# A change to a kernel

A Trainium2 kernel in Tile. Each change is traced through the code before it is run; then its result is given, and at the end why.

## The inputs

From the reference program:

~~~python
D_MODEL = 1024
BATCH = 1
SEQ = 2048
DEPTH = 1
N_MIXERS = 2
POOL_EXPAND = 2
D_POOL = POOL_EXPAND * D_MODEL
POOL_WINDOWS = (2, 4, 8, 16)
N_POOL_GROUPS = len(POOL_WINDOWS)
POOL_GROUP = D_POOL // N_POOL_GROUPS
HEAD_DIM = 64
N_HEADS = D_MODEL // HEAD_DIM
N_KV = 4
HPG = N_HEADS // N_KV
D_ATT = N_HEADS * HEAD_DIM
D_KV = N_KV * HEAD_DIM
N_BRANCH = 3
CMP_BLOCK = 32
CMP_STRIDE = 16
CMP_HIDDEN = 4 * HEAD_DIM
SEL_BLOCK = 64
SEL_TOPN = 8
WINDOW = 256
Q_BLOCK = 64
NSA_SPLITS = (D_ATT, D_KV, D_KV, D_KV, D_KV, D_KV, D_KV, D_ATT, N_BRANCH * N_HEADS)
NSA_VALUE_SLOTS = (2, 4, 6)
D_NSA_IN = sum(NSA_SPLITS)
N_POOL_LAYERS = (DEPTH + N_MIXERS - 1) // N_MIXERS
N_NSA_LAYERS = DEPTH // N_MIXERS
DN_ALPHA = (2.0 * DEPTH) ** 0.25
DN_BETA = (8.0 * DEPTH) ** -0.25
LN_EPS = 1e-5
NEG_INF = -1e30
FORCE_SCORE = 1e9
kernel_name = 'hybrid_pool_nsa_deepnorm'
_drawn_inputs = setup_inputs
def setup_inputs(seed: int = 0) -> dict:
    key = jax.random.key(seed)
    k = jax.random.split(key, 16)
    nA, nB = N_POOL_LAYERS, N_NSA_LAYERS
    def nrm(kk, shape, scale):
        return jax.random.normal(kk, shape, jnp.float32) * scale
    pool_col = jnp.asarray(np.concatenate([np.full(D_POOL, DN_BETA), np.ones(D_POOL)]), dtype=jnp.float32)
    nsa_col = jnp.asarray(np.concatenate([np.full(n, DN_BETA if s in NSA_VALUE_SLOTS else 1.0)
                                          for s, n in enumerate(NSA_SPLITS)]), dtype=jnp.float32)
    return {
        'x': nrm(k[0], (BATCH, SEQ, D_MODEL), 1.0),
        'ln_g': 1.0 + nrm(k[1], (DEPTH, D_MODEL), 0.02),
        'ln_b': nrm(k[2], (DEPTH, D_MODEL), 0.02),
        'pool_w_in': nrm(k[3], (nA, D_MODEL, 2 * D_POOL), D_MODEL ** -0.5) * pool_col,
        'pool_w_grp': nrm(k[4], (nA, N_POOL_GROUPS, POOL_GROUP, POOL_GROUP), POOL_GROUP ** -0.5),
        'pool_scale': 1.0 + nrm(k[5], (nA, D_POOL), 0.02),
        'pool_w_out': nrm(k[6], (nA, D_POOL, D_MODEL), D_POOL ** -0.5 * DN_BETA),
        'nsa_w_in': nrm(k[7], (nB, D_MODEL, D_NSA_IN), D_MODEL ** -0.5) * nsa_col,
        'nsa_cmp_pos_k': nrm(k[8], (nB, CMP_BLOCK, HEAD_DIM), 0.02),
        'nsa_cmp_w1_k': nrm(k[9], (nB, CMP_BLOCK * HEAD_DIM, CMP_HIDDEN), (CMP_BLOCK * HEAD_DIM) ** -0.5),
        'nsa_cmp_w2_k': nrm(k[10], (nB, CMP_HIDDEN, HEAD_DIM), CMP_HIDDEN ** -0.5),
        'nsa_cmp_pos_v': nrm(k[11], (nB, CMP_BLOCK, HEAD_DIM), 0.02),
        'nsa_cmp_w1_v': nrm(k[12], (nB, CMP_BLOCK * HEAD_DIM, CMP_HIDDEN), (CMP_BLOCK * HEAD_DIM) ** -0.5),
        'nsa_cmp_w2_v': nrm(k[13], (nB, CMP_HIDDEN, HEAD_DIM), CMP_HIDDEN ** -0.5),
        'nsa_w_out': nrm(k[14], (nB, D_ATT, D_MODEL), D_ATT ** -0.5 * DN_BETA),
    }
def setup_inputs(seed=0):
    import zlib
    import numpy as np
    out = dict(_drawn_inputs(seed))
    spreads = {}
    factors = {'ln_b': 2.781, 'pool_scale': 8.0}
    for name, (base, spread) in spreads.items():
        noise = np.random.default_rng([zlib.crc32(name.encode()), seed]).standard_normal(out[name].shape)
        drawn = base * np.exp(spread * noise) if base else spread * noise
        out[name] = __import__('jax').numpy.asarray(drawn.astype(out[name].dtype))
    for name, factor in factors.items():
        out[name] = (out[name] * factor).astype(out[name].dtype)
    return out
~~~

## The kernel

This version passes the check below.

~~~python
from contextlib import ExitStack
import concourse.bass as bass
import concourse.tile as tile
from concourse import mybir
from concourse._compat import with_exitstack
F32 = mybir.dt.float32
F32R = mybir.dt.float32r
AF = mybir.ActivationFunctionType
OP = mybir.AluOpType
P = 128
S = 2048
D = 1024
DP = 2048
NG = 4
GC = DP // NG
WINDOWS = (2, 4, 8, 16)
ALPHA = 2.0 ** 0.25
EPS = 1e-5
HS = S // 2
KD = D // P
KC = GC // P
NT = DP // P
NP = NT // 2
B = 512
Q = B // 2
OFF = 16
WARM = 19
ORDER = (4, 5, 6, 7, 2, 3, 0, 1)
RIGHT = ((0, "v"), (1, "v"), (4, "z"), (4, "v"), (5, "z"), (5, "v"), (6, "z"), (6, "v"))
W2 = 5
RAW = 6
SCRATCH = 1024
A_SLOT = (0, 1, 6, 2, 3, 4, 5)
class Cell:
    def __init__(self, buf=None):
        self.buf, self.w, self.r = buf, [], []
class Buf:
    def __init__(self, ring, index):
        self.ring, self.index, self.cells, self.users, self.tile = ring, index, {}, [], None
    def __getitem__(self, key):
        if key not in self.cells:
            self.cells[key] = Cell(self)
        return self.cells[key]
class Ring:
    def __init__(self, plan, n, make):
        self.plan, self.n, self.make, self.bufs, self.made = plan, n, make, [], 0
    def take(self, make=None):
        b = Buf(self, len(self.bufs))
        b.make = make or self.make
        b.gate = Op(None, 0, None)
        b.gate.before = [o.gate for o in self.bufs[-1:]]
        if b.index >= self.n:
            b.gate.before += self.bufs[b.index - self.n].users
        b.gate.n = len(self.plan.ops)
        self.plan.ops.append(b.gate)
        self.bufs.append(b)
        return b
class Op:
    def __init__(self, eng, cost, run, size=0):
        self.eng, self.cost, self.run, self.size = eng, cost, run, size
        self.deps, self.succ, self.bufs, self.start, self.before = set(), [], [], None, []
DVE_FIX, DVE_COL = 0.155, 1.04e-3
ACT_FIX, ACT_COL = 0.21, 0.84e-3
MM3 = 0.68
ISSUE = 0.42
RATE = 0.33
LANDING = 2.0
AHEAD = 3.0
SEEN = {"PE": 0.35, "ACT": 0.15, "DVE": 0.15, "POOL": 0.25}
WAIT = 0.15
class Plan:
    def __init__(self):
        self.ops = []
    def add(self, eng, cost, run, R=(), W=(), size=0):
        op = Op(eng, cost, run, size)
        deps = set()
        for c in R:
            deps.update(c.w)
        for c in W:
            deps.update(c.w)
            deps.update(c.r)
        for c in (*R, *W):
            b = c.buf
            if b is not None and b not in op.bufs:
                op.bufs.append(b)
                op.before.append(b.gate)
                if b.index >= b.ring.n:
                    deps.update(b.ring.bufs[b.index - b.ring.n].users)
        for c in R:
            c.r.append(op)
        for c in W:
            c.w, c.r = [op], []
        for b in op.bufs:
            b.users.append(op)
        deps.discard(op)
        op.deps = {d for d in deps if not (d.eng == "PE" and eng == "PE")}
        op.n = len(self.ops)
        self.ops.append(op)
        return op
    def record(self):
        t = 12.0
        for o in self.ops:
            for d in o.deps:
                d.succ.append(o)
            o.then = []
            if o.eng == "PE":
                o.due = t
                t += o.cost
        for o in self.ops:
            for d in o.before:
                d.then.append(o)
            o.then += o.succ
        for o in reversed(self.ops):
            late = min((s.due for s in o.then), default=t + 10 + 1e-3 * o.n)
            if o.eng is None:
                o.due = late
                continue
            gone = LANDING + o.size / RATE / 1e3 if o.size else SEEN[o.eng if isinstance(o.eng, str) else "DVE"]
            late -= o.cost + gone
            o.due = min(o.due, late) if o.eng == "PE" else late
        self.ops = [o for o in self.ops if o.eng is not None]
        engines = ("PE", "ACT", "DVE", "POOL", "SP")
        free = {e: 0.0 for e in engines}
        ready = {e: [] for e in engines}
        pe = [o for o in self.ops if o.eng == "PE"]
        at, bus, done = 0, 0.0, 0
        left = {o: len(o.deps) for o in self.ops}
        est = {o: 0.0 for o in self.ops}
        gone = set()
        for o in self.ops:
            if not o.deps and o.eng != "PE":
                for e in ((o.eng,) if isinstance(o.eng, str) else o.eng):
                    ready[e].append(o)
        def takes(o):
            for b in o.bufs:
                if b.tile is None:
                    for i in range(b.ring.made, b.index + 1):
                        if i >= b.ring.n and any(u.start is None for u in b.ring.bufs[i - b.ring.n].users):
                            return False
            return True
        while done < len(self.ops):
            best = None
            for e in engines:
                if e == "PE":
                    can = [pe[at]] if at < len(pe) and left[pe[at]] == 0 else []
                else:
                    can = ready[e]
                can = [o for o in can if takes(o)]
                if not can:
                    continue
                first = min(max(free[e], est[o], bus - AHEAD if o.size else 0.0) for o in can)
                o = min((o for o in can if est[o] <= first + WAIT), key=lambda o: (o.due, o.n))
                start = max(free[e], est[o])
                if o.size:
                    start = max(start, bus - AHEAD)
                if best is None or start < best[0]:
                    best = (start, e, o)
            assert best is not None, "nothing can run"
            start, e, o = best
            if e == "PE":
                at += 1
            else:
                for r in ((o.eng,) if isinstance(o.eng, str) else o.eng):
                    ready[r].remove(o)
            for b in o.bufs:
                while b.tile is None:
                    r = b.ring
                    r.bufs[r.made].tile = r.bufs[r.made].make()
                    r.made += 1
            if isinstance(o.eng, str):
                o.run()
            else:
                o.run(e)
            free[e] = end = start + o.cost
            o.start = start
            if o.size:
                bus = max(bus, end) + o.size / RATE / 1e3
                end = bus + LANDING
            else:
                end += SEEN[e]
            done += 1
            for s in o.succ:
                est[s] = max(est[s], end)
                left[s] -= 1
                if left[s] == 0 and s.eng != "PE":
                    for r in ((s.eng,) if isinstance(s.eng, str) else s.eng):
                        ready[r].append(s)
        return max(free.values())
@with_exitstack
def pool_mixer_kernel(ctx: ExitStack, tc, x, xT, wuT, wz, wg, scale, wo, ln_g, ln_b, out):
    nc = tc.nc
    plan = Plan()
    const = ctx.enter_context(tc.tile_pool(name="const", bufs=1))
    xp = ctx.enter_context(tc.tile_pool(name="xp", bufs=KD // 2))
    wp = ctx.enter_context(tc.tile_pool(name="wp", bufs=W2))
    rp = ctx.enter_context(tc.tile_pool(name="rp", bufs=RAW))
    zp = ctx.enter_context(tc.tile_pool(name="zp", bufs=2))
    vp = ctx.enter_context(tc.tile_pool(name="vp", bufs=1))
    np_ = ctx.enter_context(tc.tile_pool(name="np", bufs=2))
    sm = ctx.enter_context(tc.tile_pool(name="sm", bufs=4))
    ps = ctx.enter_context(tc.tile_pool(name="ps", bufs=8, space=bass.MemoryType.PSUM))
    dr = ctx.enter_context(tc.tile_pool(name="dr", bufs=1, space=bass.MemoryType.DRAM))
    halo = const.tile([P, NT, OFF], F32, name="halo")
    sc = const.tile([P, NT], F32, name="sc")
    inv = const.tile([P, OFF], F32, name="inv")
    mhalf = const.tile([P, 1], F32, name="mhalf")
    gain = const.tile([P, D], F32, name="gain")
    shift = const.tile([P, D], F32, name="shift")
    wv_d = [dr.tile([P, 2, KD, P], F32, name=f"wv{p}") for p in range(NP)]
    g_d = [[dr.tile([P, 7, B], F32, name=f"g{h}_{p}") for p in range(NP)] for h in range(2)]
    wt_d = [dr.tile([P, 4, B], F32, name=f"wt{k}") for k in range(NP)]
    banks = Ring(plan, 8, lambda: ps.tile([P, B], F32, name="acc"))
    raws = Ring(plan, RAW, lambda: rp.tile([P, 2, B], F32, name="raw"))
    w2s = Ring(plan, W2, lambda: wp.tile([P, 2, 2, B], F32R, name="w2"))
    zr = Ring(plan, 2, lambda: zp.tile([P, 2, HS], F32, name="z"))
    vr = Ring(plan, 1, lambda: vp.tile([P, 2, OFF + HS], F32, name="v"))
    nr = Ring(plan, 2, lambda: np_.tile([P, OFF + HS], F32, name="n"))
    xhs = Ring(plan, KD // 2, lambda: xp.tile([P, 7, B], F32R, name="xh"))
    xls = Ring(plan, KD // 2, lambda: xp.tile([P, 7, B], F32R, name="xl"))
    mvs = Ring(plan, 4, lambda: sm.tile([P, 2], F32, name="mv"))
    rstds = Ring(plan, 4, lambda: sm.tile([P, 1], F32, name="rstd"))
    statss = Ring(plan, 8, lambda: sm.tile([P, 2, 6], F32, name="stats", bufs=8))
    cells = {}
    def cell(*key):
        return cells.setdefault(key, Cell())
    def f32(ap):
        return ap.bitcast(F32)
    def dve(cols, run, R, W):
        return plan.add("DVE", DVE_FIX + DVE_COL * cols, run, R, W)
    def act(cols, run, R, W):
        return plan.add("ACT", ACT_FIX + ACT_COL * cols, run, R, W)
    def dma(kb, run, R, W):
        return plan.add("SP", ISSUE, run, R, W, size=kb)
    def split(cols, hi, lo, src, R, H, L):
        act(cols, lambda: nc.scalar.activation(hi(), src(), AF.Copy), R, H)
        dve(cols, lambda: nc.vector.tensor_sub(lo(), src(), f32(hi())), [*R, *H], L)
    def mm3(o, a, b, first, last, R, W):
        def run():
            (ah, al), (bh, bl), acc = a(), b(), o()
            nc.tensor.matmul(acc, ah, bh, start=first, stop=False, skip_group_check=True)
            nc.tensor.matmul(acc, ah, bl, start=False, stop=False, skip_group_check=True)
            nc.tensor.matmul(acc, al, bh, start=False, stop=last, skip_group_check=True)
        plan.add("PE", MM3, run, R, W)
    def sums(t, a11, a21, a12, a22, cols, C, T):
        dve(cols, lambda: nc.vector.scalar_tensor_tensor(t()[:, 0], a21(), -1.0, a22(), op0=OP.mult, op1=OP.subtract),
            [C[1], C[3]], [T[0]])
        dve(cols, lambda: nc.vector.scalar_tensor_tensor(t()[:, 1], t()[:, 0], -1.0, a11(),
                                                         op0=OP.mult, op1=OP.subtract), [T[0], C[0]], [T[1]])
        dve(cols, lambda: nc.vector.tensor_sub(t()[:, 2], a11(), a21()), [C[0], C[1]], [T[2]])
        dve(cols, lambda: nc.vector.tensor_sub(t()[:, 3], a12(), t()[:, 1]), [C[2], T[1]], [T[3]])
    accs, wgs = {}, {}
    def fold(g, c):
        if c == 0:
            accs[g] = [banks.take() for _ in range(KD)]
        acc = accs[g]
        if c % 2 == 0:
            rg, tg = raws.take(), w2s.take()
            wgs[g] = tg
            r0 = c * P
            fine = g == 0 and c == 0
            for i in range(2):
                dma(256, lambda i=i: nc.sync.dma_start(rg.tile[:, i], wg[g, r0 + i * P:r0 + (i + 1) * P, :]),
                    [], [rg[i]])
                if fine:
                    split(B, lambda i=i: tg.tile[:, 0, i], lambda i=i: tg.tile[:, 1, i], lambda i=i: rg.tile[:, i],
                          [rg[i]], [tg["h", i]], [tg["l", i]])
                if i == 0 and fine:
                    ru, tu = load_u(g, c)
            if not fine:
                split(2 * B, lambda: tg.tile[:, 0], lambda: tg.tile[:, 1], lambda: rg.tile, [rg[0], rg[1]],
                      [tg["h", 0], tg["h", 1]], [tg["l", 0], tg["l", 1]])
                ru, tu = load_u(g, c)
        else:
            ru, tu = load_u(g, c)
        tg, i = wgs[g], c % 2
        for m in range(KD):
            b = m // 4
            cols = slice((m % 4) * P, (m % 4 + 1) * P)
            mm3(lambda m=m: acc[m].tile,
                lambda b=b, cols=cols: (tu.tile[:, 0, b, cols], tu.tile[:, 1, b, cols]),
                lambda: (tg.tile[:, 0, i], tg.tile[:, 1, i]), c == 0, c == KC - 1,
                [tu["h", b], tu["l", b], tg["h", i], tg["l", i]], [acc[m]["d"]])
        if c < KC - 1:
            return
        for half in range(2):
            if g == NG - 1 and half == 1:
                e = vr.take(lambda: vp.tile([P, 2, 2, 4, P], F32, name="v"))
            else:
                e = zr.take(lambda: zp.tile([P, 2, 2, 4, P], F32, name="z"))
            for k in range(4):
                def ev(eng, k=k, e=e, half=half):
                    o = e.tile[:, :, :, k, :]
                    a = acc[half * 4 + k].tile.rearrange("p (q c i) -> p q c i", q=2, c=2)
                    if eng == "ACT":
                        nc.scalar.activation(o, a, AF.Copy)
                    else:
                        nc.vector.tensor_copy(o, a)
                plan.add(("ACT", "DVE"), 0.65, ev, [acc[half * 4 + k]["d"]], [e[k]])
            for q in range(2):
                p = 2 * g + q
                dma(512, lambda q=q, p=p, e=e, half=half: nc.sync.dma_start(wv_d[p][:, :, half * 4:half * 4 + 4, :],
                                                                            e.tile[:, q]),
                    [e[k] for k in range(4)], [cell("wv", p, half)])
    def load_u(g, c):
        ru, tu = raws.take(), w2s.take()
        r = g * GC + c * P
        fine = g == 0 and c == 0
        for b in range(2):
            dma(256, lambda b=b: nc.sync.dma_start(ru.tile[:, b], wuT[r:r + P, b * B:(b + 1) * B]), [], [ru[b]])
            if fine:
                split(B, lambda b=b: tu.tile[:, 0, b], lambda b=b: tu.tile[:, 1, b], lambda b=b: ru.tile[:, b],
                      [ru[b]], [tu["h", b]], [tu["l", b]])
        if not fine:
            split(2 * B, lambda: tu.tile[:, 0], lambda: tu.tile[:, 1], lambda: ru.tile, [ru[0], ru[1]],
                  [tu["h", 0], tu["h", 1]], [tu["l", 0], tu["l", 1]])
        return ru, tu
    xh, xl = {}, {}
    GROUP = (0, 1, 1, 3, 3, 3, 3)
    def x_job(h, k, half):
        ra, rs = nr.take(), nr.take()
        if half == 0:
            xh[h, k], xl[h, k] = xhs.take(), xls.take()
        H, L = xh[h, k], xl[h, k]
        cols = slice(half * Q, (half + 1) * Q)
        def blocks(b):
            return b.tile[:, :4 * Q].rearrange("p (a b) -> p a b", a=4)
        for a in range(2):
            kk = k + a * KD // 2
            src = xT[kk * P:(kk + 1) * P, h * HS:(h + 1) * HS].rearrange("p (a b) -> p a b", a=2)[:, :, cols]
            dma(256, lambda a=a, src=src: nc.sync.dma_start(blocks(ra)[:, 2 * a:2 * a + 2], src), [], [ra[a]])
        C = [ra[0], ra[0], ra[1], ra[1]]
        sums(lambda: blocks(rs), *[lambda i=i: blocks(ra)[:, i] for i in range(4)], Q, C, [rs[i] for i in range(4)])
        for to, frm, n, R in ((0, 0, 1, [ra[0]]), (1, 2, 2, [ra[1]]), (3, 0, 4, [rs[i] for i in range(4)])):
            src = rs if to == 3 else ra
            split(n * Q, lambda to=to, n=n: H.tile[:, to:to + n, cols], lambda to=to, n=n: L.tile[:, to:to + n, cols],
                  lambda src=src, frm=frm, n=n: blocks(src)[:, frm:frm + n], R, [H[to, half]], [L[to, half]])
    zs = {}
    def up(h, p, kind):
        e, o, t1, t2 = (raws.take() for _ in range(4))
        for c, b in enumerate((e, o)):
            if kind == "z":
                dma(512, lambda c=c, b=b: nc.sync.dma_start(b.tile.rearrange("p a b -> p (a b)"), wz[p, c]), [], [b["d"]])
            else:
                dma(512, lambda c=c, b=b: nc.sync.dma_start(b.tile.rearrange("p a b -> p (a b)"),
                                                            wv_d[p][:, c].rearrange("p k i -> p (k i)")),
                    [cell("wv", p, 0), cell("wv", p, 1)], [b["d"]])
        w = [w2s.take() for _ in range(4)]
        def sp(i, src, R, n=2):
            split(n * B, lambda: w[i].tile[:, 0, :n], lambda: w[i].tile[:, 1, :n], src, R, [w[i]["h"]], [w[i]["l"]])
        sp(0, lambda: e.tile, [e["d"]])
        dve(B, lambda: nc.vector.tensor_sub(t1.tile[:, 0], e.tile[:, 0], o.tile[:, 0]), [e["d"], o["d"]], [t1[0]])
        dve(B, lambda: nc.vector.tensor_add(t1.tile[:, 1], o.tile[:, 1], t1.tile[:, 0]), [o["d"], t1[0]], [t1[1]])
        sp(1, lambda: t1.tile, [t1[0], t1[1]])
        dve(B, lambda: nc.vector.tensor_sub(t2.tile[:, 0], o.tile[:, 1], o.tile[:, 0]), [o["d"]], [t2[0]])
        dve(B, lambda: nc.vector.tensor_sub(t2.tile[:, 1], e.tile[:, 1], t1.tile[:, 1]), [e["d"], t1[1]], [t2[1]])
        sp(2, lambda: t2.tile, [t2[0], t2[1]])
        sp(3, lambda: o.tile[:, 1:2], [o["d"]], 1)
        acc = {b: banks.take() for b in "YVX"}
        if kind == "z":
            zs[p] = me = zr.take()
            off = 0
        else:
            me = vr.take()
            off = OFF
            if h == 0:
                plan.add("POOL", 0.2, lambda: nc.gpsimd.memset(me.tile[:, :, :OFF], 0.0), [], [me["o"]])
            else:
                plan.add("POOL", 0.3, lambda: nc.gpsimd.tensor_copy(me.tile[:, :, :OFF], halo[:, 2 * p:2 * p + 2, :]),
                         [cell("halo", p)], [me["o"]])
        fin = AF.Silu if kind == "z" else AF.Copy
        def dest(c, half):
            return me.tile[:, c, off + half * B:off + (half + 1) * B]
        def product(j, b, i, n, start):
            slot = A_SLOT[j - 1]
            for k in range(4):
                cols = slice(k * P, (k + 1) * P)
                H, L = xh[h, k], xl[h, k]
                mm3(lambda: acc[b].tile, lambda cols=cols: (w[i].tile[:, 0, n, cols], w[i].tile[:, 1, n, cols]),
                    lambda H=H, L=L: (H.tile[:, slot], L.tile[:, slot]), start and k == 0, k == 3,
                    [w[i]["h"], w[i]["l"], *[X[GROUP[slot], q] for X in (H, L) for q in range(2)]], [acc[b]["d"]])
        def copy(c, half, b, func=AF.Copy):
            act(B, lambda: nc.scalar.activation(dest(c, half), acc[b].tile, func), [acc[b]["d"]], [me[c, half]])
        def add(c, half, b):
            dve(B, lambda: nc.vector.tensor_add(dest(c, half), dest(c, half), acc[b].tile),
                [acc[b]["d"], me[c, half]], [me[c, half]])
        product(1, "Y", 0, 0, True)
        act(B, lambda: nc.scalar.activation(acc["X"].tile, acc["Y"].tile, AF.Copy), [acc["Y"]["d"]], [acc["X"]["d"]])
        product(5, "V", 1, 0, True)
        copy(1, 1, "V")
        product(6, "X", 1, 1, False)
        copy(1, 0, "X")
        product(2, "Y", 0, 1, False)
        copy(0, 0, "Y", fin)
        product(7, "X", 2, 0, False)
        add(1, 1, "X")
        product(3, "V", 3, 0, False)
        add(1, 0, "V")
        product(4, "X", 2, 1, False)
        copy(0, 1, "X", fin)
        if kind == "z":
            act(2 * B, lambda: nc.scalar.activation(me.tile[:, 1], me.tile[:, 1], fin), [me[1, 0], me[1, 1]],
                [me[1, 0], me[1, 1]])
            return
        win = WINDOWS[p // 2]
        z = zs[p]
        if h == 0:
            plan.add("POOL", 0.3, lambda: nc.gpsimd.tensor_copy(halo[:, 2 * p:2 * p + 2, :], me.tile[:, :, HS:]),
                     [me[0, 1], me[1, 1]], [cell("halo", p)])
        for c in range(2):
            V = [me["o"], me[c, 0], me[c, 1]]
            t = 2 * p + c
            cur = None
            if win == 2:
                cur = n = nr.take()
                dve(HS, lambda n=n, c=c: nc.vector.tensor_sub(n.tile[:, OFF:], me.tile[:, c, OFF - 1:OFF + HS - 1],
                                                              me.tile[:, c, OFF:]), V, [n["d"]])
                if h == 0:
                    dve(1, lambda n=n: nc.vector.memset(n.tile[:, OFF:OFF + 1], 0.0), [n["d"]], [n["d"]])
            else:
                d = 1
                while d < win:
                    n = nr.take()
                    def shifted(n=n, s=cur, d=d, c=c):
                        a = me.tile[:, c] if s is None else s.tile
                        lo = OFF - (win - 2 * d)
                        nc.vector.tensor_add(n.tile[:, lo:], a[:, lo:], a[:, lo - d:OFF + HS - d])
                    dve(HS, shifted, V if cur is None else [cur["d"]], [n["d"]])
                    cur = n
                    d *= 2
                if h == 0:
                    dve(OFF, lambda n=n: nc.vector.scalar_tensor_tensor(
                        n.tile[:, OFF:OFF + win - 1], n.tile[:, OFF:OFF + win - 1], float(win), inv[:, :win - 1],
                        op0=OP.mult, op1=OP.mult), [n["d"], cell("inv")], [n["d"]])
                dve(HS, lambda n=n, c=c: nc.vector.scalar_tensor_tensor(
                    n.tile[:, OFF:], n.tile[:, OFF:], 1.0 / win, me.tile[:, c, OFF:], op0=OP.mult, op1=OP.subtract),
                    [n["d"], *V], [n["d"]])
            dve(HS * 1.04, lambda n=n, c=c, t=t: nc.vector.scalar_tensor_tensor(
                z.tile[:, c], n.tile[:, OFF:], sc[:, t:t + 1], z.tile[:, c], op0=OP.mult, op1=OP.mult),
                [n["d"], cell("sc"), z[c, 0], z[c, 1]], [z[c, 0], z[c, 1]])
        def t():
            return me.tile.rearrange("p a b -> p (a b)")[:, :4 * B].rearrange("p (a b) -> p a b", a=4)
        T = [me["t", i] for i in range(4)]
        for c in T:
            c.r = [u for k in ("o", (0, 0), (0, 1), (1, 0), (1, 1)) for u in (*me[k].r, *me[k].w)]
        sums(t, lambda: z.tile[:, 0, :B], lambda: z.tile[:, 0, B:], lambda: z.tile[:, 1, :B], lambda: z.tile[:, 1, B:],
             B, [z[0, 0], z[0, 1], z[1, 0], z[1, 1]], T)
        dma(256, lambda: nc.sync.dma_start(g_d[h][p][:, 0], z.tile[:, 0, :B]), [z[0, 0]], [cell("g", h, p, 0)])
        dma(512, lambda: nc.sync.dma_start(g_d[h][p][:, 1:3], z.tile[:, 1].rearrange("p (a b) -> p a b", a=2)),
            [z[1, 0], z[1, 1]], [cell("g", h, p, 1), cell("g", h, p, 2)])
        for i in (0, 2):
            dma(512, lambda i=i: nc.sync.dma_start(g_d[h][p][:, 3 + i:5 + i], t()[:, i:i + 2]), [T[i], T[i + 1]],
                [cell("g", h, p, 3 + i), cell("g", h, p, 4 + i)])
    def right_sums(k):
        u, v = raws.take(), raws.take()
        for a, b in enumerate((u, v)):
            r = (2 * k + a) * P
            dma(512, lambda r=r, b=b: nc.sync.dma_start(b.tile, wo[r:r + P, :].rearrange("p (a b) -> p a b", a=2)),
                [], [b[0], b[1]])
        b11, b12, b21, b22 = (lambda: u.tile[:, 0]), (lambda: u.tile[:, 1]), (lambda: v.tile[:, 0]), (lambda: v.tile[:, 1])
        dve(B, lambda: nc.vector.tensor_sub(b11(), b11(), b12()), [u[0], u[1]], [u[0]])
        dve(B, lambda: nc.vector.tensor_sub(b12(), b22(), b12()), [u[1], v[1]], [u[1]])
        dve(B, lambda: nc.vector.tensor_add(b22(), b22(), b11()), [v[1], u[0]], [v[1]])
        dve(B, lambda: nc.vector.tensor_sub(b21(), b21(), b22()), [v[0], v[1]], [v[0]])
        dma(512, lambda: nc.sync.dma_start(wt_d[k][:, 0:2], u.tile), [u[0], u[1]], [cell("wt", k, 0), cell("wt", k, 1)])
        dma(512, lambda: nc.sync.dma_start(wt_d[k][:, 2:4], v.tile), [v[0], v[1]], [cell("wt", k, 2), cell("wt", k, 3)])
    def down(h):
        Z = [banks.take() for _ in range(4)]
        Y = [banks.take() for _ in range(4)]
        places = [zr.take(), zr.take(), vr.take()]
        stats = {(half, m): statss.take() for half in range(2) for m in range(4)}
        def row(half, m):
            if half == 0:
                b = places[m // 2]
                return b, lambda: b.tile[:, m % 2]
            if m < 2:
                b = places[2]
                return b, lambda: b.tile[:, m, :D]
            b = places[1 + m]
            return b, lambda: b.tile[:, :D]
        def load_rows(rows):
            for half, m in rows:
                if half == 1 and m >= 2:
                    places.append(nr.take())
                b, r = row(half, m)
                r0 = h * HS + half * B + m * P
                dma(512, lambda r=r, r0=r0: nc.sync.dma_start(r(), x[r0:r0 + P, :]), [], [b[half, m, 0], b[half, m, 1]])
        def load(j, k, raw):
            even, odd = (wo[(2 * k + a) * P:(2 * k + a + 1) * P, :] for a in range(2))
            one, two = slice(0, B), slice(B, D)
            t = wt_d[k]
            right, R = {1: (even[:, one], []), 2: (odd[:, one], []), 3: (odd[:, two], []),
                        4: (t[:, 2], [cell("wt", k, 2)]), 5: (t[:, 0], [cell("wt", k, 0)]),
                        6: (t[:, 3], [cell("wt", k, 3)]), 7: (t[:, 1], [cell("wt", k, 1)])}[j]
            slot = A_SLOT[j - 1]
            dma(256, lambda: nc.sync.dma_start(raw.tile[:, 0], g_d[h][k][:, slot]), [cell("g", h, k, slot)], [raw[0]])
            dma(256, lambda: nc.sync.dma_start(raw.tile[:, 1], right), R, [raw[1]])
        def step_of(j, k):
            raw, w = raws.take(), w2s.take()
            load(j, k, raw)
            split(2 * B, lambda: w.tile[:, 0], lambda: w.tile[:, 1], lambda: raw.tile, [raw[0], raw[1]], [w["h"]], [w["l"]])
            return (lambda: (w.tile[:, 0, 0], w.tile[:, 1, 0])), (lambda: (w.tile[:, 0, 1], w.tile[:, 1, 1])), [w["h"], w["l"]]
        def spare_step(j, k, b):
            raw = raws.take()
            load(j, k, raw)
            split(2 * B, lambda: b.tile[:, 0:2], lambda: b.tile[:, 2:4], lambda: raw.tile, [raw[0], raw[1]],
                  [b["h"]], [b["l"]])
            return (lambda: (b.tile[:, 0], b.tile[:, 2])), (lambda: (b.tile[:, 1], b.tile[:, 3])), [b["h"], b["l"]]
        def rest_step(j, k, bs):
            raw = raws.take()
            load(j, k, raw)
            for i, b in enumerate(bs):
                split(B, lambda b=b: b.tile[:, 4], lambda b=b: b.tile[:, 5], lambda i=i: raw.tile[:, i], [raw[i]],
                      [b["h2"]], [b["l2"]])
            return ((lambda: (bs[0].tile[:, 4], bs[0].tile[:, 5])), (lambda: (bs[1].tile[:, 4], bs[1].tile[:, 5])),
                    [b[c] for b in bs for c in ("h2", "l2")])
        def mm(bank, ops, m, first, last):
            left, right, R = ops
            cols = slice(m * P, (m + 1) * P)
            mm3(lambda: bank[m].tile, lambda: tuple(a[:, cols] for a in left()), right, first, last, R, [bank[m]["d"]])
        def read(j, m):
            half, n = {1: (0, 0), 2: (0, 0), 6: (0, 1), 5: (1, 1), 7: (1, 1), 3: (0, 1), 4: (1, 0)}[j]
            bank = (Z if j in (2, 5, 3) else Y)[m]
            b, r = row(half, m)
            c = b[half, m, n]
            cols = slice(n * B, (n + 1) * B)
            if j in (1, 6, 5, 4):
                dve(B, lambda: nc.vector.scalar_tensor_tensor(r()[:, cols], r()[:, cols], ALPHA, bank.tile,
                                                              op0=OP.mult, op1=OP.add), [bank["d"], c], [c])
            else:
                dve(B, lambda: nc.vector.tensor_add(r()[:, cols], r()[:, cols], bank.tile), [bank["d"], c], [c])
            if j in (2, 7, 3, 4):
                st = stats[half, m]
                dve(B, lambda: nc.vector.bn_stats(st.tile[:, n, :], r()[:, cols]), [c], [st[n]])
        def norm(half, m):
            b, r = row(half, m)
            st, mv, rstd = stats[half, m], mvs.take(), rstds.take()
            c = [b[half, m, 0], b[half, m, 1]]
            dve(64, lambda: nc.vector.bn_aggr(mv.tile, st.tile.rearrange("p a b -> p (a b)")), [st[0], st[1]], [mv["d"]])
            dve(1, lambda: nc.vector.tensor_scalar_add(rstd.tile, mv.tile[:, 1:2], EPS), [mv["d"]], [rstd["d"]])
            plan.add("POOL", 1.4, lambda: nc.gpsimd.tensor_tensor(rstd.tile, rstd.tile, mhalf, op=OP.pow),
                     [rstd["d"], cell("mhalf")], [rstd["d"]])
            dve(1.04 * D, lambda: nc.vector.scalar_tensor_tensor(r(), r(), mv.tile[:, 0:1], gain, op0=OP.subtract,
                                                                 op1=OP.mult), [mv["d"], cell("gain"), st[0], st[1], *c], c)
            dve(1.04 * D, lambda: nc.vector.scalar_tensor_tensor(r(), r(), rstd.tile, shift, op0=OP.mult, op1=OP.add),
                [rstd["d"], cell("shift"), *c], c)
            r0 = h * HS + half * B + m * P
            dma(512, lambda: nc.sync.dma_start(out[r0:r0 + P, :], r()), c, [])
        def add_x(m):
            b, r = row(1, m)
            dve(B, lambda: nc.vector.scalar_tensor_tensor(Y[m].tile, r()[:, :B], ALPHA, Y[m].tile, op0=OP.mult,
                                                          op1=OP.add), [Y[m]["d"], b[1, m, 0]], [Y[m]["d"]])
        def last_norm(m, pieces):
            b, r = row(1, m)
            st, mv, rstd = stats[1, m], mvs.take(), rstds.take()
            dve(B, lambda: nc.vector.bn_stats(st.tile[:, 0, :], Y[m].tile), [Y[m]["d"]], [st[0]])
            dve(64, lambda: nc.vector.bn_aggr(mv.tile, st.tile.rearrange("p a b -> p (a b)")), [st[0], st[1]], [mv["d"]])
            dve(1, lambda: nc.vector.tensor_scalar_add(rstd.tile, mv.tile[:, 1:2], EPS), [mv["d"]], [rstd["d"]])
            plan.add("POOL", 1.4, lambda: nc.gpsimd.tensor_tensor(rstd.tile, rstd.tile, mhalf, op=OP.pow),
                     [rstd["d"], cell("mhalf")], [rstd["d"]])
            for n in range(2):
                cols = slice(n * B, (n + 1) * B)
                dve(B, lambda n=n, cols=cols: nc.vector.scalar_tensor_tensor(
                    r()[:, cols], Y[m].tile if n == 0 else r()[:, cols], mv.tile[:, 0:1], gain[:, cols],
                    op0=OP.subtract, op1=OP.mult),
                    [mv["d"], cell("gain"), st[0], st[1], Y[m]["d"], b[1, m, n]], [b[1, m, n]])
            r0 = h * HS + B + m * P
            for lo, hi in pieces:
                cols = slice(lo, hi)
                c = b[1, m, "out", lo]
                c.w = [*b[1, m, 0].w, *b[1, m, 1].w]
                dve(hi - lo, lambda cols=cols: nc.vector.scalar_tensor_tensor(
                    r()[:, cols], r()[:, cols], rstd.tile, shift[:, cols], op0=OP.mult, op1=OP.add),
                    [rstd["d"], cell("shift"), c], [c])
                dma((hi - lo) // 2, lambda cols=cols: nc.sync.dma_start(out[r0:r0 + P, cols], r()[:, cols]), [c], [])
        load_rows([(0, m) for m in range(4)] + [(1, 0), (1, 1)])
        n = 0
        for j in (1, 2, 6, 5, 7) if h == 1 else (1, 2, 6, 5, 7, 3, 4):
            bank = Z if j in (2, 5, 3) else Y
            if j == 5:
                load_rows([(1, 2), (1, 3)])
            for i, k in enumerate(ORDER):
                ops = step_of(j, k)
                for m in range(4):
                    mm(bank, ops, m, i == 0 and j in (1, 2, 5), i == NP - 1)
                n += 1
                if h == 0 and n % 3 == 0 and n // 3 <= 8:
                    x_job(1, (n // 3 - 1) // 2, (n // 3 - 1) % 2)
            for m in range(4):
                read(j, m)
                if j == 3:
                    norm(0, m)
                if j == 4:
                    norm(1, m)
        if h == 0:
            return
        spare = [(xhs if i % 2 == 0 else xls).take() for i in range(8)]
        ops = {}
        for i, k in enumerate(ORDER):
            ops[3, k] = spare_step(3, k, spare[i])
        for i, k in enumerate(ORDER):
            ops[4, k] = rest_step(4, k, spare[2 * i:2 * i + 2]) if i < 4 else step_of(4, k)
        for m in range(4):
            add_x(m)
        for m in range(4):
            for j, bank in ((3, Z), (4, Y)):
                for i, k in enumerate(ORDER):
                    mm(bank, ops[j, k], m, False, i == NP - 1)
                if j == 3:
                    read(j, m)
                    norm(0, m)
                else:
                    last_norm(m, ((0, D),) if m < 3 else ((0, 384), (384, 768), (768, D)))
    def constants():
        nc.vector.memset(mhalf, -0.5)
    plan.add("POOL", 0.3, lambda: nc.gpsimd.iota(inv, pattern=[[1, OFF]], base=1, channel_multiplier=0,
                                                 allow_small_or_imprecise_dtypes=True), [], [cell("inv")])
    dve(OFF, lambda: nc.vector.reciprocal(inv, inv), [cell("inv")], [cell("inv")])
    dve(1, constants, [], [cell("mhalf")])
    for g in range(NG):
        for c in range(KC):
            fold(g, c)
            i = g * KC + c
            if i % 2 == 0:
                x_job(0, i // 4, i // 2 % 2)
    dma(8, lambda: nc.sync.dma_start(sc, scale), [], [cell("sc")])
    dve(4, lambda: nc.vector.tensor_scalar_mul(sc[:, :GC // P], sc[:, :GC // P], 0.5), [cell("sc")], [cell("sc")])
    dma(512, lambda: nc.sync.dma_start(gain, ln_g.to_broadcast([P, D])), [], [cell("gain")])
    dma(512, lambda: nc.sync.dma_start(shift, ln_b.to_broadcast([P, D])), [], [cell("shift")])
    for h in range(2):
        for i, p in enumerate(ORDER):
            for kind in "zv":
                up(h, p, kind)
                if h == 0 and (i, kind) in RIGHT:
                    right_sums(ORDER[RIGHT.index((i, kind))])
        down(h)
    warm = const.tile([P, 2 * P], mybir.dt.bfloat16, name="warm")
    tiny = const.tile([P, 1], F32, name="tiny")
    nc.vector.memset(warm, 0.0)
    nc.vector.memset(tiny, 0.0)
    nc.scalar.activation(tiny, tiny, AF.Silu)
    acc = ps.tile([P, B], F32, name="acc")
    for i in range(WARM):
        nc.tensor.matmul(acc[:, :2 * P], warm[:, :P], warm, start=True, stop=True)
    plan.record()
_OUT = (1, S, D)
def kernel(**inputs):
    import numpy as np
    import concourse.bacc as bacc
    from concourse.bass_utils import run_bass_kernel_spmd
    x = np.asarray(inputs["x"])[0]
    w_in = np.asarray(inputs["pool_w_in"])[0]
    wz = w_in[:, DP:].reshape(KD, P, NP, 2, P).transpose(2, 3, 1, 0, 4).reshape(NP, 2, P, KD * P)
    host = {
        "x": x,
        "xT": x.T,
        "wuT": w_in[:, :DP].T,
        "wz": wz,
        "wg": np.asarray(inputs["pool_w_grp"])[0],
        "scale": np.asarray(inputs["pool_scale"])[0].reshape(NT, P).T,
        "wo": np.asarray(inputs["pool_w_out"])[0],
        "ln_g": np.asarray(inputs["ln_g"])[0:1],
        "ln_b": np.asarray(inputs["ln_b"])[0:1],
    }
    nc = bacc.Bacc("TRN2", target_bir_lowering=False, num_devices=1, dynamic_dma_scratch_size=SCRATCH)
    arrays, args = {}, {}
    for name, a in host.items():
        a = np.ascontiguousarray(a)
        arrays[f"in_{name}"] = a
        args[name] = nc.dram_tensor(f"in_{name}", a.shape, mybir.dt.from_np(a.dtype), kind="ExternalInput").ap()
    out = nc.dram_tensor("out_y", _OUT, F32, kind="ExternalOutput").ap()
    with tile.TileContext(nc) as tc:
        pool_mixer_kernel(tc, **args, out=out.rearrange("b s d -> (b s) d"))
    r = run_bass_kernel_spmd(nc, [arrays], core_ids=[0])
    return r.results[0]["out_y"]
~~~

## The check

Each version is built for the chip and then run in the instruction-level simulator with its race detector on. The run must end, and the outputs must be finite and agree with the reference within bounds. A version can fail by a data race, a semaphore race, a deadlock, NaN or inf, wrong values, a read of memory that it has not written, or a refusal by the build. The simulator fills memory that was never written with NaN and refuses most reads of bytes that still belong to an earlier tile. Tile gives a tile its slot at its first write; tiles of one tag take their slots in the order in which the code first writes them, while other ready work may be reordered; a deadlock over slots is found when the kernel is built. The race detector takes semaphore waits and drains, with what follows from them, as order. Queue order serves between TensorE's matmuls and transposes, except in the row-tile case below; on another engine it does not order a compute instruction's write after an earlier compute instruction's read, whatever the distance. It also counts as data races, when nothing orders them, two engines on one PSUM bank and 32-partition quadrant, reads included; two matmuls from different row tiles of one tiling mode into one bank and quadrant; and two Pool instructions in which different Q7 cores both read or both write the same 16 partitions, the cores being counted from each operand's start partition. A wait on an engine's compute instruction covers its earlier compute instructions. Most reads of SBUF or PSUM bytes last written under another tensor's name are refused, padding included.

## Change 1, to the kernel above

~~~diff
--- before.py
+++ after.py
@@ -241,6 +241,24 @@
             nc.tensor.matmul(acc, ah, bl, start=False, stop=False, skip_group_check=True)
             nc.tensor.matmul(acc, al, bh, start=False, stop=last, skip_group_check=True)
         plan.add("PE", MM3, run, R, W)
+    def mm3_pair(oa, ob, aa, ab, b, swap, first, last, R, W):
+        def run():
+            (bh, bl) = b()
+            both = [(oa(), aa()), (ob(), ab())]
+            for i, (x, y) in enumerate(((0, 0), (0, 1), (1, 0))):
+                for half in range(2):
+                    o, w = both[half ^ swap]
+                    rows = slice(half * P // 2, (half + 1) * P // 2)
+                    ins = nc.tensor.matmul(o, w[x][rows], (bh, bl)[y][rows], start=first and i == 0,
+                                           stop=last and i == 2, skip_group_check=True, tile_position=(half * P // 2, 0)).ins
+                    key = W[half ^ swap]
+                    if i == 0 and key in last_use and last_use[key][0] != half:
+                        tc.add_manual_dep(ins, last_use[key][1], SYNC, reason="bank")
+                    last_use[key] = half, ins.name
+        plan.add("PE", MM3, run, R, W)
+    last_use = {}
+    SYNC = mybir.DependencyInfo(mybir.DependencyClass.Sync, mybir.DependencyReason.DATA)
+    PAIRS = ((0, 2, 0), (1, 3, 0), (0, 2, 1), (1, 3, 1))
     def sums(t, a11, a21, a12, a22, cols, C, T):
         dve(cols, lambda: nc.vector.scalar_tensor_tensor(t()[:, 0], a21(), -1.0, a22(), op0=OP.mult, op1=OP.subtract),
             [C[1], C[3]], [T[0]])
@@ -273,13 +291,13 @@
         else:
             ru, tu = load_u(g, c)
         tg, i = wgs[g], c % 2
-        for m in range(KD):
-            b = m // 4
-            cols = slice((m % 4) * P, (m % 4 + 1) * P)
-            mm3(lambda m=m: acc[m].tile,
-                lambda b=b, cols=cols: (tu.tile[:, 0, b, cols], tu.tile[:, 1, b, cols]),
-                lambda: (tg.tile[:, 0, i], tg.tile[:, 1, i]), c == 0, c == KC - 1,
-                [tu["h", b], tu["l", b], tg["h", i], tg["l", i]], [acc[m]["d"]])
+        for b in range(2):
+            for m, n, swap in PAIRS:
+                left = [lambda b=b, cols=slice(a * P, (a + 1) * P): (tu.tile[:, 0, b, cols], tu.tile[:, 1, b, cols])
+                        for a in (m, n)]
+                mm3_pair(lambda b=b, m=m: acc[4 * b + m].tile, lambda b=b, n=n: acc[4 * b + n].tile, *left,
+                         lambda: (tg.tile[:, 0, i], tg.tile[:, 1, i]), swap, c == 0 and not swap, c == KC - 1 and swap == 1,
+                         [tu["h", b], tu["l", b], tg["h", i], tg["l", i]], [acc[4 * b + m]["d"], acc[4 * b + n]["d"]])
         if c < KC - 1:
             return
         for half in range(2):
@@ -517,6 +535,12 @@
             left, right, R = ops
             cols = slice(m * P, (m + 1) * P)
             mm3(lambda: bank[m].tile, lambda: tuple(a[:, cols] for a in left()), right, first, last, R, [bank[m]["d"]])
+        def mm_rows(bank, ops, first, last):
+            left, right, R = ops
+            for m, n, swap in PAIRS:
+                a, b = (lambda cols=slice(i * P, (i + 1) * P): tuple(t[:, cols] for t in left()) for i in (m, n))
+                mm3_pair(lambda m=m: bank[m].tile, lambda n=n: bank[n].tile, a, b, right, swap, first and not swap,
+                         last and swap == 1, R, [bank[m]["d"], bank[n]["d"]])
         def read(j, m):
             half, n = {1: (0, 0), 2: (0, 0), 6: (0, 1), 5: (1, 1), 7: (1, 1), 3: (0, 1), 4: (1, 0)}[j]
             bank = (Z if j in (2, 5, 3) else Y)[m]
@@ -580,8 +604,7 @@
                 load_rows([(1, 2), (1, 3)])
             for i, k in enumerate(ORDER):
                 ops = step_of(j, k)
-                for m in range(4):
-                    mm(bank, ops, m, i == 0 and j in (1, 2, 5), i == NP - 1)
+                mm_rows(bank, ops, i == 0 and j in (1, 2, 5), i == NP - 1)
                 n += 1
                 if h == 0 and n % 3 == 0 and n // 3 <= 8:
                     x_job(1, (n // 3 - 1) // 2, (n // 3 - 1) % 2)
~~~

### Trace

1. The hunks in order.
 - Hunk 1 adds `mm3_pair`, `last_use`, `SYNC` and `PAIRS`. It emits K=64 matmuls at `tile_position` (0,0) and (64,0) into two PSUM banks, with a manual dependency when a bank changes row half.
 - Hunk 2 (`fold`) replaces eight `mm3` calls by 2×4 pair calls over the banks `acc[4*b+m]` and `acc[4*b+n]`.
 - Hunk 3 adds `mm_rows` in `down`, which does the same over the four banks of Z or Y.
 - Hunk 4 calls `mm_rows` in the main loop of `down`. The tail for j = 3, 4 at h == 1 keeps the full-height `mm`.
 - No pool, tag, tile shape or DMA changes.

2. Arithmetic of one pair. With swap 0, half 0 uses `both[0]` (bank m, rows 0:64) and half 1 uses `both[1]` (bank n, rows 64:128). With swap 1, half 0 goes to bank n and half 1 to bank m. Over `PAIRS`, bank 0 receives half 0 in call 0 and half 1 in call 2. Bank 2 receives half 1, then half 0. Banks 1 and 3 do likewise in calls 1 and 3. The (x, y) list gives hi·hi, hi·lo and lo·hi, the three products of `mm3`. Each bank gets both K halves of all three exactly once, and `w` and `o` come from the same entry, so columns and bank agree.

3. Start and stop flags. For c = 0, `first` is `c == 0 and not swap`, so each bank is started by its i = 0 matmul of swap 0: half 0 for bank m, half 1 for bank n. The swap 1 calls have start False and add. At c = 1 and c = 3 nothing starts. Stop is set only at swap 1, i = 2, c = KC-1 = 3, once per bank. A start clears a whole bank, but each tile owns its own bank and all 512 columns are written. In `down`, j = 1, 2, 5 start and j = 6, 7, 3, 4 accumulate, as before the change.

4. Operand shapes. `tu.tile[:, 0, b, cols]` is [128, 128], and `[rows]` gives [64, 128] starting at partition 0 or 64. `tg.tile[:, 0, i][rows]` is [64, 512] at the same partition. The Trainium skill's tensor page requires the row position to match the operands' start partition, among 0/32/64/96; (64, 0) does. Output is 128 partitions from 0 and 512 fp32, one bank. In `mm_rows`, `left()` gives [128, 512] views, which become [128, 128] and then [64, 128]. The skill does not say anything special about float32r with row tiling.

5. Closures. `left` binds `b` and `cols` as defaults, and the bank lambdas bind `m`, `n` and `b`. `tg` and `i` are fixed per `fold` call and are not reassigned after `tg, i = wgs[g], c % 2`. The generator in `mm_rows` binds `cols` when each lambda is made. `last_use` and `SYNC` are assigned before `plan.record()` runs anything. `Cell` hashes by identity.

6. Do two row tiles meet in one bank? Inside a call, half 0 and half 1 write different banks, which is allowed. Run by hand for `fold`, c = 0, b = 0.
 - Call (0,2,0): bank 0 ends with `last_use` = (0, its i = 2 name), bank 2 with (1, its i = 2 name).
 - Call (1,3,0): banks 1 and 3 likewise.
 - Call (0,2,1), i = 0, half 0 goes to bank 2: the stored half is 1, so a dependency on bank 2's last matmul is added. Half 1 goes to bank 0: the stored half is 0, so another is added. At i = 1, 2 the row tile is unchanged and queue order serves.
 - At c = 1, call (0,2,0), bank 0 has stored half 1 and now gets half 0: dependency added. The same holds at c = 3.
 Every change of half occurs at i = 0, where the test stands, and the stored name is always the latest matmul into that bank because `last_use` is updated at every i.

7. Is that edge a real wait, in the right direction? The call is `tc.add_manual_dep(ins, last_use[key][1], SYNC, ...)`, with the later instruction first and the earlier one's name second. This matches the form in which a later instruction holds an edge to the earlier one. The class is `Sync`, not `NoSync`; the automatic TensorE pair gets only queue order, and the explicit Sync class asks for a semaphore. How the builder merges it with an automatic edge is not printed, so this remains a residual risk rather than a found fault.

8. Could PE instructions be emitted in another order than `last_use` assumes? `record` takes PE work only from `pe[at]`, in plan order, so `run` is called in that order. Later reordering cannot break a bank's chain, since its matmuls depend on each other by write-after-write.

9. A bank passing to a new tile starts with a fresh cell, so no manual edge is added. Apart from the warm-up's bank, the previous contents were read by ACT or DVE (`ev`, `copy`, `add`, `read`). The new tile's first write waits for that read, and the read waited for the last matmul, which covers earlier ones. In `down`, the Y cells persist from j = 1 to 6 to 7 and the manual edge fires as well as the wait on `read`.

10. Mixing full-height matmuls with row tiles. `up` uses `mm3` on later tiles of the same banks, after an evacuation. In the h == 1 tail, `mm` accumulates into Z after `read(5, m)` and into Y after `read(7, m)` and `add_x`. These are a different tiling mode, and ACT or DVE accesses separate them from the row tiles.

11. PSUM bits for the seeded bank. `up` has ACT write X and then `product(6, "X", 1, 1, False)`, which needs the bits set. The PSUM page says bits are set on the columns written in the quadrants written; the pair matmuls write 512 columns on 128 partitions, so `fold` leaves all eight banks fully set, including the one the warm-up half-filled. `add_x` likewise writes over banks whose bits are set.

12. Slots. First writes are now banks 0, 2, 1, 3, but `record` makes 0, 1, 2 in ring order. `takes` demands that all users of index i-8 have started for every tile made, so at most eight unreleased tiles exist when a first write is emitted. At `down`, the banks are Z = n..n+3 and Y = n+4..n+7. The first pair takes Y[0] and Y[2], which now needs bank n-2, the last `up`'s V, to be finished. V's readers wait for earlier PE work and `me`, whose previous users are ACT, DVE, POOL and DMA work that precedes it. Nothing waits on a later matmul, so no cycle forms.

13. Plan cells. Each pair puts both bank cells in W, so `c.w` is the last call touching that bank, and evacuation of bank 0 follows call (0,2,1). PE-to-PE dependencies are dropped there, which is harmless given the in-order list.

14. Weighing. No certain fault was met. The riskiest access is the swap 1 matmul from the other row half into a bank just written. `tc.add_manual_dep(ins, last_use[key][1], SYNC, reason="bank")` orders it on every change of half. If that edge produced no wait, the failure would be a data race; a builder rule against float32r row tiles is a smaller risk. The forecast is that the version passes.

Verdict before the run: it passes the check (chance of passing: 79 in 100).

### Result

The version failed with a data race.

~~~text
PsumBankConflict: PSUM bank conflict (core 0): PE WRITE(acc_177) and the earlier PE WRITE(acc_177) both use PSUM bank 6, partitions 0-31, and nothing orders them: the earlier instruction is PE instruction #44 and engine PE is only synchronized with PE instructions through #0. PSUM collision: two Tensor Engine matmuls from different row tiles (stationary operands at SBUF partitions 64 and 0, tiling mode 64x128) write the same PSUM bank quadrant (partitions 0-127 and 0-127) without ordering. The PE array runs different row tiles of one tiling mode concurrently; on trn2 this is NRT error 1004 (PSUM_COLLISION) at 4 or more fp32 columns per matmul and silently wrong sums at 1-2 columns.
Prior Instruction I-183 :  PE Matmult out=[dt.float32@acc_177_set:[[512, 128], [1, 512]]] in=[dt.float32r@w2_162_set+131072:[[2048, 64], [1, 512]], dt.float32r@w2_166_set+132352:[[2048, 64], [1, 128]]] start_tensor_calc=False stop_tensor_calc=False tile_size=(64, 128) tile_position=(64, 0) 
Current Instruction I-196 :  PE Matmult out=[dt.float32@acc_177_set:[[512, 128], [1, 512]]] in=[dt.float32r@w2_162_set:[[2048, 64], [1, 512]], dt.float32r@w2_166_set+256:[[2048, 64], [1, 128]]] start_tensor_calc=False stop_tensor_calc=False tile_size=(64, 128) tile_position=(0, 0) 
~~~

## Why change 1 failed

Another version passed the same check. Against the failing version (the hunks that bear on the fault; 2 others are left out):

~~~diff
--- before.py
+++ after.py
@@ -241,24 +242,6 @@
             nc.tensor.matmul(acc, ah, bl, start=False, stop=False, skip_group_check=True)
             nc.tensor.matmul(acc, al, bh, start=False, stop=last, skip_group_check=True)
         plan.add("PE", MM3, run, R, W)
-    def mm3_pair(oa, ob, aa, ab, b, swap, first, last, R, W):
-        def run():
-            (bh, bl) = b()
-            both = [(oa(), aa()), (ob(), ab())]
-            for i, (x, y) in enumerate(((0, 0), (0, 1), (1, 0))):
-                for half in range(2):
-                    o, w = both[half ^ swap]
-                    rows = slice(half * P // 2, (half + 1) * P // 2)
-                    ins = nc.tensor.matmul(o, w[x][rows], (bh, bl)[y][rows], start=first and i == 0,
-                                           stop=last and i == 2, skip_group_check=True, tile_position=(half * P // 2, 0)).ins
-                    key = W[half ^ swap]
-                    if i == 0 and key in last_use and last_use[key][0] != half:
-                        tc.add_manual_dep(ins, last_use[key][1], SYNC, reason="bank")
-                    last_use[key] = half, ins.name
-        plan.add("PE", MM3, run, R, W)
-    last_use = {}
-    SYNC = mybir.DependencyInfo(mybir.DependencyClass.Sync, mybir.DependencyReason.DATA)
-    PAIRS = ((0, 2, 0), (1, 3, 0), (0, 2, 1), (1, 3, 1))
     def sums(t, a11, a21, a12, a22, cols, C, T):
         dve(cols, lambda: nc.vector.scalar_tensor_tensor(t()[:, 0], a21(), -1.0, a22(), op0=OP.mult, op1=OP.subtract),
             [C[1], C[3]], [T[0]])
@@ -291,13 +274,13 @@
         else:
             ru, tu = load_u(g, c)
         tg, i = wgs[g], c % 2
-        for b in range(2):
-            for m, n, swap in PAIRS:
-                left = [lambda b=b, cols=slice(a * P, (a + 1) * P): (tu.tile[:, 0, b, cols], tu.tile[:, 1, b, cols])
-                        for a in (m, n)]
-                mm3_pair(lambda b=b, m=m: acc[4 * b + m].tile, lambda b=b, n=n: acc[4 * b + n].tile, *left,
-                         lambda: (tg.tile[:, 0, i], tg.tile[:, 1, i]), swap, c == 0 and not swap, c == KC - 1 and swap == 1,
-                         [tu["h", b], tu["l", b], tg["h", i], tg["l", i]], [acc[4 * b + m]["d"], acc[4 * b + n]["d"]])
+        for m in range(KD):
+            b = m // 4
+            cols = slice((m % 4) * P, (m % 4 + 1) * P)
+            mm3(lambda m=m: acc[m].tile,
+                lambda b=b, cols=cols: (tu.tile[:, 0, b, cols], tu.tile[:, 1, b, cols]),
+                lambda: (tg.tile[:, 0, i], tg.tile[:, 1, i]), c == 0, c == KC - 1,
+                [tu["h", b], tu["l", b], tg["h", i], tg["l", i]], [acc[m]["d"]])
         if c < KC - 1:
             return
         for half in range(2):
@@ -535,12 +518,6 @@
             left, right, R = ops
             cols = slice(m * P, (m + 1) * P)
             mm3(lambda: bank[m].tile, lambda: tuple(a[:, cols] for a in left()), right, first, last, R, [bank[m]["d"]])
-        def mm_rows(bank, ops, first, last):
-            left, right, R = ops
-            for m, n, swap in PAIRS:
-                a, b = (lambda cols=slice(i * P, (i + 1) * P): tuple(t[:, cols] for t in left()) for i in (m, n))
-                mm3_pair(lambda m=m: bank[m].tile, lambda n=n: bank[n].tile, a, b, right, swap, first and not swap,
-                         last and swap == 1, R, [bank[m]["d"], bank[n]["d"]])
         def read(j, m):
             half, n = {1: (0, 0), 2: (0, 0), 6: (0, 1), 5: (1, 1), 7: (1, 1), 3: (0, 1), 4: (1, 0)}[j]
             bank = (Z if j in (2, 5, 3) else Y)[m]
@@ -598,13 +575,19 @@
                 dma((hi - lo) // 2, lambda cols=cols: nc.sync.dma_start(out[r0:r0 + P, cols], r()[:, cols]), [c], [])
         load_rows([(0, m) for m in range(4)] + [(1, 0), (1, 1)])
         n = 0
-        for j in (1, 2, 6, 5, 7) if h == 1 else (1, 2, 6, 5, 7, 3, 4):
-            bank = Z if j in (2, 5, 3) else Y
+        seq = [[(j, i) for i in range(NP)] for j in ((1, 2, 6, 5, 7) if h == 1 else (1, 2, 6, 5, 7, 3, 4))]
+        if h == 1:
+            one, two = seq[:2]
+            seq[:2] = [one[:LAST] + two[:LAST] + one[LAST:], two[LAST:]]
+        for steps in seq:
+            j = steps[-1][0]
             if j == 5:
                 load_rows([(1, 2), (1, 3)])
-            for i, k in enumerate(ORDER):
-                ops = step_of(j, k)
-                mm_rows(bank, ops, i == 0 and j in (1, 2, 5), i == NP - 1)
+            for jj, i in steps:
+                bank = Z if jj in (2, 5, 3) else Y
+                ops = step_of(jj, ORDER[i])
+                for m in range(4):
+                    mm(bank, ops, m, i == 0 and jj in (1, 2, 5), i == NP - 1)
                 n += 1
                 if h == 0 and n % 3 == 0 and n // 3 <= 8:
                     x_job(1, (n // 3 - 1) // 2, (n // 3 - 1) % 2)
~~~

The message names two matmuls in `fold`. The offsets identify them. In I-183, 132352 = 64·2048 + 1024 + 256: rows 64 up, low part, columns of m = 2, b = 0, with the high right operand. That is i = 2, half 1 of pair `(0, 2, 0)`. I-196 (+256) is i = 0, half 0 of `(0, 2, 1)`, same columns and bank.

Here `last_use` holds half 1, so `tc.add_manual_dep(ins, last_use[key][1], SYNC, reason="bank")` runs. Yet the message reports PE "only synchronized with PE instructions through #0", so no semaphore wait came of it. Why the edge gave no wait is not printed.

The deciding rule, in the check and the message, is that queue order does not serve across row tiles of one tiling mode that write one bank and quadrant. The Trainium skill's PSUM page agrees: different row tiles cannot access one bank at the same time, and software must synchronize them.

The printed hunks remove `mm3_pair` and `mm_rows`, restore full-height `mm3` in `fold` and call the full-height `mm` in the main loop of `down`. The last one also reorders steps at h == 1, which does not bear on this fault. Each bank is then written by a single row position, so queue order serves: a cure.

On a chip, the PSUM page has such collisions give error 1004 at 4 or more columns (here 512). But the six matmuls of `(1, 3, 0)` stand between the pair and no page gives a safe distance, so harm here is unclear (not run).

The trace in hindsight. Step 7 went wrong: "the explicit Sync class asks for a semaphore". It took the name of the class for an emitted wait, admitted that the merging was unseen, and filed the gap as "a residual risk rather than a found fault". Step 14 then named the very access that failed, the swap 1 matmul from the other row half, and passed it with the false statement that the edge "orders it on every change of half".

Step 7 itself recorded that an automatic TensorE pair gets only queue order. The printed code has no other order: `add` drops PE-to-PE dependencies, and no DVE or ACT access lies between the swap 0 and swap 1 calls on a bank. So everything hung on one undemonstrated edge, while both row halves were put into one PSUM tile, the case where queue order is known not to suffice. That should have pulled the forecast to a failure by data race.

The arithmetic and the list of half changes in steps 2 to 6 hold; the message's offsets match step 6's first trip. The slot count of step 12 recounts correctly.

To carry over. When K-halves of a matmul are issued as row tiles, check whether two row positions accumulate into one PSUM bank; if only a hand-added PE-to-PE dependency separates them, do not count it as a wait unless the printed code shows one.
